# A change to a kernel

A Trainium2 kernel in Tile for eight cores. Each change is traced through the code before it is run; then its result is given, and at the end why.

## The inputs

From the reference program:

~~~python
D_MODEL = 1024
BATCH = 1
SEQ = 1024
DEPTH = 2
D_MIX = D_MODEL
CONV_WIDTH = D_MIX // 4
CONV_GROUPS = 4
CONV_K = 31
MLA_HEADS = 8
MLA_NOPE = 64
MLA_ROPE = 32
MLA_QK = MLA_NOPE + MLA_ROPE
MLA_V = 64
MLA_WIDTH = MLA_HEADS * MLA_V
Q_LORA = 768
KV_LORA = 256
ROPE_THETA = 10000.0
Q_BLOCK = 128
SG_WIDTH = D_MIX - CONV_WIDTH - MLA_WIDTH
SG_HEADS = 4
SG_HEAD_DIM = SG_WIDTH // SG_HEADS
SG_CHUNK = 128
IN_SIZES = (CONV_WIDTH, CONV_WIDTH, CONV_WIDTH,
            Q_LORA, KV_LORA, MLA_ROPE, MLA_WIDTH,
            SG_WIDTH, SG_WIDTH, SG_WIDTH)
IN_COLS = 3 * CONV_WIDTH + Q_LORA + KV_LORA + MLA_ROPE + MLA_WIDTH + 3 * SG_WIDTH
EPS = 1e-6
kernel_name = 'hybrid_conv_mla_sgu_parallel_heads'
_drawn_inputs = setup_float32
def setup_float32(seed: int = 0) -> dict:
    key = jax.random.key(0)
    ks = jax.random.split(key, 24)
    f32 = jnp.float32
    def nrm(k, shape, scale):
        return jax.random.normal(k, shape, f32) * scale
    def gain(k, shape):
        return 1.0 + 0.02 * jax.random.normal(k, shape, f32)
    L = DEPTH
    return {
        'x': jax.random.normal(ks[0], (BATCH, SEQ, D_MODEL), f32),
        'norm_g': gain(ks[1], (L, D_MODEL)),
        'w_in': nrm(ks[2], (L, D_MODEL, IN_COLS), D_MODEL ** -0.5),
        'conv_w': nrm(ks[3], (L, CONV_K, CONV_WIDTH), CONV_K ** -0.5),
        'conv_b': nrm(ks[4], (L, CONV_WIDTH), 0.01),
        'conv_ln_g': gain(ks[5], (L, CONV_WIDTH)),
        'conv_ln_b': nrm(ks[6], (L, CONV_WIDTH), 0.01),
        'conv_pw_w': nrm(ks[7], (L, CONV_WIDTH, CONV_WIDTH), CONV_WIDTH ** -0.5),
        'conv_pw_b': nrm(ks[8], (L, CONV_WIDTH), 0.01),
        'q_norm_g': gain(ks[9], (L, Q_LORA)),
        'w_uq': nrm(ks[10], (L, Q_LORA, MLA_HEADS * MLA_QK), Q_LORA ** -0.5),
        'kv_norm_g': gain(ks[11], (L, KV_LORA)),
        'w_ukv': nrm(ks[12], (L, KV_LORA, MLA_HEADS * (MLA_NOPE + MLA_V)), KV_LORA ** -0.5),
        'qk_q_g': gain(ks[13], (L, MLA_QK)),
        'qk_k_g': gain(ks[14], (L, MLA_QK)),
        'sg_ln_g': gain(ks[15], (L, SG_WIDTH)),
        'sg_ln_b': nrm(ks[16], (L, SG_WIDTH), 0.01),
        'sg_w': nrm(ks[17], (L, SG_HEADS, SG_CHUNK, SG_CHUNK), SG_CHUNK ** -0.5),
        'sg_b': 1.0 + nrm(ks[18], (L, SG_HEADS, SG_CHUNK), 0.1),
        'branch_norm_g': gain(ks[19], (L, D_MIX)),
        'w_out': nrm(ks[20], (L, D_MIX, D_MODEL), D_MIX ** -0.5),
    }
def setup_float32(seed=0):
    import zlib
    import numpy as np
    out = dict(_drawn_inputs(seed))
    spreads = {}
    factors = {'conv_b': 5.094,
     'conv_ln_g': 4.318,
     'conv_ln_b': 8.0,
     'conv_pw_b': 5.572,
     'q_norm_g': 4.163,
     'qk_q_g': 4.172,
     'qk_k_g': 4.588,
     'sg_ln_g': 8.0,
     'sg_ln_b': 27.406,
     'branch_norm_g': 2.699}
    for name, (base, spread) in spreads.items():
        noise = np.random.default_rng([zlib.crc32(name.encode()), seed]).standard_normal(out[name].shape)
        drawn = base * np.exp(spread * noise) if base else spread * noise
        out[name] = __import__('jax').numpy.asarray(drawn.astype(out[name].dtype))
    for name, factor in factors.items():
        out[name] = (out[name] * factor).astype(out[name].dtype)
    return out
def setup_inputs():
    return {k: jnp.asarray(v).astype(jnp.bfloat16) for k, v in setup_float32(0).items()}
~~~

## The kernel

This version passes the check below. Parts that the changes do not touch are left out, as marked.

~~~python
import math
import numpy as np
# ... lines 3 to 8 stand in the diff
AF = mybir.ActivationFunctionType
ALU = mybir.AluOpType
AX = mybir.AxisListType
GROUPS = [list(range(8))]
# ... lines 13 to 18 left out
def _tables():
# ... lines 20 to 22 left out
    cs = np.concatenate([np.cos(ang), np.sin(ang)], axis=1).astype(np.float32)
    ident = np.eye(128, dtype=np.float32)
# ... lines 25 to 27 left out
    tri = (i[:, None] <= i[None, :]).astype(np.float32)
    cb = np.concatenate([ident, mq, mk, tri], axis=1).astype(ml_dtypes.bfloat16)
    blk = np.zeros((4, 256), np.float32)
    for g in range(4):
        blk[g, g * 64:(g + 1) * 64] = 1.0
    return cs, cb, blk.astype(ml_dtypes.bfloat16)
def kernel(tc, ins, outs):
    nc = tc.nc
    V, S, G, PE = nc.vector, nc.scalar, nc.gpsimd, nc.tensor
# ... lines 37 to 39 left out
    blk_d = nc.inline_tensor(blk_np, name="const_blk")
    pid_sp = nc.sync.partition_id()
    pid_v = nc.vector.partition_id()
    import contextlib
    with contextlib.ExitStack() as es:
        cp = es.enter_context(tc.sbuf_pool(name="const", bufs=1))
        wp = es.enter_context(tc.sbuf_pool(name="wts", bufs=1))
# ... lines 47 to 53 left out
        def fl(shape=(128, 512), dt=F32):
            _n[0] += 1
            return pp.tile(list(shape), dt, tag="fl", bufs=2, name=f"fl{_n[0]}")
        def tp(shape=(128, 1024), dt=HF):
# ... lines 58 to 62 left out
        x_sb = ap.tile([128, 1024], BF, tag="xbf", name="x_in")
        nc.sync.dma_start(out=x_sb[:], in_=ins["x"][0])
        cb = cp.tile([128, 512], BF, name="cb")
        nc.scalar.dma_start(out=cb[:], in_=cb_d[:, :])
# ... lines 67 to 79 stand in the diff
            t = wp.tile([128, 8, n], BF, tag=name, name=f"{name}_{l}")
            ks = 8 // split
            for s in range(split):
# ... lines 83 to 143 stand in the diff
        eps = cp.tile([128, 1], F32, name="eps")
        V.memset(eps[:], EPS)
# ... lines 146 to 196 stand in the diff
            res = []
            for m, b in outs_:
                o = sm(n)
                if b is None:
                    S.activation(o[:], L[:], AF.Exp, scale=m)
                else:
                    S.activation(o[:], L[:], AF.Exp, scale=m, bias=b)
                res.append(o)
            return L, res
        def sigm(in_, n, scale, name, dt=F32):
            e = ap.tile([128, n], F32, tag=f"sg{n}", bufs=2, name=name)
            S.activation(e[:], in_, AF.Exp, scale=scale)
            S.activation(e[:], e[:], AF.Ln, bias=1.0)
            S.activation(e[:], e[:], AF.Exp, scale=-1.0)
            return e
        kvsrc = ap.tile([128, 8, 192], HF, name="kvsrc")
        qsrc = ap.tile([128, 8, 128], HF, name="qsrc")
        G.memset(qsrc[96:128], 0.0)
        G.memset(kvsrc[96:128, :, 0:128], 0.0)
        G.memset(kvsrc[96:97, :, 0:128], 1.0)
        def a2a(dst, src, stream, pat="R p S f -> S p R f", rep=False):
            with tc.collective(replica_groups=GROUPS, shared_outs=[dst], sems=1, stream=stream) as cc:
                (recv,) = cc.sems
                kw = {"repeat": pat} if rep else {"rearrange": pat}
                inc = cc.remote_dma_broadcast_einops(dst, src, remote_sem=recv, **kw)
                cc.wait_inc(recv, inc, acquire=[dst])
        class St:
            pass
        def tok_bc(ap_, n, m):
# ... lines 226 to 245 stand in the diff
            L, (rstd, rstd2) = rs(ssx[:], 1, 1.0 / 1024, [(-0.5, None), (-1.0, None)])
            nhL, nrstd = sm(), sm()
            G.tensor_scalar(out=nhL[:], in0=L[:], scalar1=-0.5, scalar2=None, op0=ALU.mult)
            G.tensor_scalar(out=nrstd[:], in0=rstd[:], scalar1=-1.0, scalar2=None, op0=ALU.mult)
            def f_aag():
                z.pa = fl()
                for k in range(8):
                    PE.matmul(z.pa[:], hT[:, k, :], w["aag"][:, k, :], start=(k == 0), stop=(k == 7))
                sa = sigm(z.pa[:, 256:512], 256, nrstd[:], f"sa{l}")
                z.u = ap.tile([128, 256], HF, tag="u", name=f"u{l}")
                V.scalar_tensor_tensor(out=z.u[:], in0=z.pa[:, 0:256], scalar=rstd[:], in1=sa[:], op0=ALU.mult, op1=ALU.mult)
            def f_uT():
                put = fl((128, 8, 128), HF)
                for c in range(2):
                    PE.transpose(put[:, c, :], z.u[:, c * 128:(c + 1) * 128], idh)
                z.ub = ap.tile([128, 2, 160], HF, tag="ub", name=f"ub{l}")
                V.tensor_copy(z.ub[:, :, 30:158], put[:, 0:2, :])
                hs = ap.tile([128, 2, 32], HF, tag="hs", name=f"hs{l}")
                G.memset(hs[:], 0.0)
                G.tensor_copy(out=hs[:, :, 0:30], in_=z.ub[:, :, 128:158])
                hd = ap.tile([128, 9, 64], HF, tag="hd", name=f"hd{l}")
                G.memset(hd[:, 0, :], 0.0)
                a2a(hd[:, 1:9, :], hs[:].rearrange("p a b -> p (a b)"), f"h{l}", pat="R p f -> S p R f", rep=True)
                V.tensor_copy(z.ub[:, :, 0:30],
                              hd[:, bass.ds(pid_v, 1), :].rearrange("p o (a b) -> p (o a) b", a=2)[:, :, 0:30])
            def f_uv():
                z.puv = fl()
                for k in range(8):
                    PE.matmul(z.puv[:], hT[:, k, :], w["uv"][:, k, :], start=(k == 0), stop=(k == 7))
                gsq = ap.tile([128, 512], F32, tag="gsq", name=f"gsq{l}")
                S.activation(gsq[:], z.puv[:], AF.Square, scale=rstd[:])
                V.tensor_scalar(out=gsq[:], in0=gsq[:], scalar1=2 * 0.7978845608 * 0.044715, scalar2=2 * 0.7978845608,
                                op0=ALU.mult, op1=ALU.add)
# ... lines 279 to 282 left out
                bn, mv = sm(6), sm(2)
                V.bn_stats(bn[:], z.gu[:, 256:512])
                V.bn_aggr(mv[:], bn[:])
                _, (rsg,) = rs(mv[:, 1:2], 1, 1.0, [(-0.5, None)])
# ... lines 287 to 294 stand in the diff
                    PE.matmul(pz[:, 0:256], hT[:, k, :], w["zc"][:, k, :], start=(k == 0), stop=(k == 7))
                for k in range(8):
                    PE.matmul(pz[:, 256:512], hT[:, k, :], w["zs"][:, k, :], start=(k == 0), stop=(k == 7))
                sz = sigm(pz[:], 512, nrstd[:], f"sz{l}")
                z.gz = ap.tile([128, 512], HF, tag="gz", name=f"gz{l}")
                V.scalar_tensor_tensor(out=z.gz[:], in0=pz[:], scalar=rstd[:], in1=sz[:], op0=ALU.mult, op1=ALU.mult)
            def f_zm():
                pzm = fl()
                for k in range(8):
                    PE.matmul(pzm[:], hT[:, k, :], w["zm"][:, k, :], start=(k == 0), stop=(k == 7))
                szm = sigm(pzm[:], 512, nrstd[:], f"szm{l}")
                z.gm = ap.tile([128, 512], HF, tag="gm", name=f"gm{l}")
                V.scalar_tensor_tensor(out=z.gm[:], in0=pzm[:], scalar=rstd[:], in1=szm[:], op0=ALU.mult, op1=ALU.mult)
# ... lines 308 to 316 stand in the diff
                sss = sm()
                S.activation(junk[:, 0:256], ys[:], AF.Square, accum_out=sss[:])
                _, (r_s,) = rs(sss[:], 1, 1.0 / 256, [(-0.5, None)])
                z.ysn = ap.tile([128, 256], HF, tag="ysn", name=f"ysn{l}")
                V.tensor_scalar(out=z.ysn[:], in0=ys[:], scalar1=r_s[:], scalar2=None, op0=ALU.mult)
            def f_ysT():
# ... lines 323 to 329 stand in the diff
                    z.pcv = fl()
# ... lines 331 to 337 stand in the diff
                    V.bn_aggr(mv2[:], bn2[:])
                    _, (rcl,) = rs(mv2[:, 1:2], 1, 1.0, [(-0.5, None)])
                    z.cn = ap.tile([128, 256], HF, tag="cn", name=f"cn{l}")
                    V.tensor_scalar(out=z.cn[:], in0=z.pcv[:, 0:256], scalar1=mv2[:, 0:1], scalar2=rcl[:],
                                    op0=ALU.subtract, op1=ALU.mult)
            def f_cnT():
                pct = fl((128, 8, 128), HF)
                for c in range(2):
# ... lines 346 to 353 stand in the diff
                V.tensor_tensor(out=z.csl[:].rearrange("p a b -> p (a b)"), in0=clf, in1=scl[:], op=ALU.mult)
            def f_pw():
# ... lines 356 to 362 stand in the diff
                S.activation(junk[:, 256:512], yc[:], AF.Square, accum_out=ssc[:])
                _, (r_c,) = rs(ssc[:], 1, 1.0 / 256, [(-0.5, None)])
                z.ycn = ap.tile([128, 256], HF, tag="ycn", name=f"ycn{l}")
                V.tensor_scalar(out=z.ycn[:], in0=yc[:], scalar1=r_c[:], scalar2=None, op0=ALU.mult)
            def f_ycT():
# ... lines 368 to 394 stand in the diff
                    PE.matmul(pk[:, c * 128:(c + 1) * 128], w["kv"][:, k, c * 128:(c + 1) * 128], hT[:, k, :],
                              start=(k == 0), stop=(k == 7))
            for k in range(8):
# ... lines 398 to 410 stand in the diff
            cqg = ap.tile([128, 6, 128], HF, tag="cqg", name=f"cqg{l}")
            cqs = ap.tile([128, 6, 128], HF, tag="cqs", name=f"cqs{l}")
            pss = cr()
            for i in range(2):
                pq = cr((128, 3, 128))
                for cc_ in range(3):
                    c = 3 * i + cc_
# ... lines 418 to 424 stand in the diff
                PE.matmul(pss[:, 0:1], cks[:, k, :], ones[:, 0:1], start=(k == 0), stop=(k == 1))
            pkn = cr((128, 8, 64))
            pv = cr((128, 8, 64))
            uk = w["ukv"][:].rearrange("p k (h d) -> p k h d", h=8)
            for k in range(2):
                PE.matmul(pkn[:], ckg[:, k, :], uk[:, k, :, 0:64], start=(k == 0), stop=(k == 1))
            for k in range(2):
                PE.matmul(pv[:], ckg[:, k, :], uk[:, k, :, 64:128], start=(k == 0), stop=(k == 1))
            Lkv, lnskv, skv, skv2 = sm(), sm(), sm(), sm()
            S.activation(Lkv[:], pss[:, 0:1], AF.Ln, bias=eps[:], scale=rstd2[:])
            V.tensor_scalar(out=lnskv[:], in0=Lkv[:], scalar1=-0.5, scalar2=nhL[:], op0=ALU.mult, op1=ALU.add)
            S.activation(skv[:], lnskv[:], AF.Exp)
            S.activation(skv2[:], lnskv[:], AF.Exp, scale=2.0)
            ksq = ap.tile([128, 8, 64], F32, tag="ksq", name=f"ksq{l}")
            S.activation(ksq[:], pkn[:], AF.Square)
            kss, krb, ssk = sm(8), sm(), sm(8)
            V.tensor_reduce(out=kss[:], in_=ksq[:], axis=AX.X, op=ALU.add)
            G.tensor_tensor(out=krb[:], in0=krss[:], in1=rstd2[:], op=ALU.mult)
            V.tensor_scalar(out=ssk[:], in0=kss[:], scalar1=skv2[:], scalar2=krb[:], op0=ALU.mult, op1=ALU.add)
            _, (fk, krs) = rs(ssk[:], 8, 1.0 / 96, [(-0.5, lnskv[:]), (-0.5, nhL[:])])
            kf = ap.tile([128, 8, 96], HF, tag="kf", name=f"kf{l}")
            V.tensor_tensor(out=kf[:, :, 0:64], in0=pkn[:], in1=tok_bc(fk[:], 8, 64), op=ALU.mult)
            V.tensor_tensor(out=kf[:, :, 64:96], in0=kr[:].unsqueeze(1).to_broadcast([128, 8, 32]), in1=tok_bc(krs[:], 8, 32),
                            op=ALU.mult)
            S.activation(kvsrc[:, :, 128:192], pv[:], AF.Copy, scale=skv[:])
            for k in range(6):
                PE.matmul(pss[:, 1:2], cqs[:, k, :], ones[:, 0:1], start=(k == 0), stop=(k == 5))
            lnsq, Lq, sq2 = sm(), sm(), sm()
            S.activation(Lq[:], pss[:, 1:2], AF.Ln, bias=eps[:], scale=rstd2[:])
            V.tensor_scalar(out=lnsq[:], in0=Lq[:], scalar1=-0.5, scalar2=nhL[:], op0=ALU.mult, op1=ALU.add)
            S.activation(sq2[:], lnsq[:], AF.Exp, scale=2.0)
            fill("afterkv")
            qf = ap.tile([128, 8, 96], HF, tag="qf", name=f"qf{l}")
            qss = sm(8)
            pqs = []
            for i in range(2):
                pq = cr((128, 4, 96))
                for k in range(6):
                    PE.matmul(pq[:], cqg[:, k, :], w["uq"][:, k, 384 * i:384 * i + 384], start=(k == 0), stop=(k == 5))
                qsq = ap.tile([128, 4, 96], F32, tag="qsq", bufs=2, name=f"qsq{l}{i}")
                S.activation(qsq[:], pq[:], AF.Square, scale=96.0 ** -0.5)
                V.tensor_reduce(out=qss[:, 4 * i:4 * i + 4], in_=qsq[:], axis=AX.X, op=ALU.add)
                pqs.append(pq)
            ptk = tp((128, 8, 128))
# ... lines 469 to 474 stand in the diff
            _, (fq,) = rs(qss[:], 8, sq2[:], [(-0.5, lnsq[:])])
            for i in range(2):
                V.tensor_tensor(out=qf[:, 4 * i:4 * i + 4], in0=pqs[i][:], in1=tok_bc(fq[:, 4 * i:4 * i + 4], 4, 96), op=ALU.mult)
# ... lines 478 to 494 stand in the diff
            mbs, pts, po_t = {}, {}, {}
            def a_S(i):
                nk = (i + 1) * 128
                nt = (nk + 511) // 512
                mb = sm(1, HF)
                mx = sm(2)
                for t in range(nt):
                    wd = min(512, nk - 512 * t)
                    ps = cr()
                    dg = (t == nt - 1)
                    PE.matmul(ps[:, 0:wd].rearrange("p (a b) -> p a b", b=128), qd[0:96, i, :],
                              kvd[0:96, 4 * t:4 * t + wd // 128, 0:128], start=True, stop=not dg)
                    if dg:
                        PE.matmul(ps[:, wd - 128:wd], ident, mq, start=False, stop=True)
# ... lines 509 to 515 left out
            def a_M(i):
                pm = tp((128, 512), F32)
                PE.matmul(pm[96:97, 0:128], mbs[i][:], idh[:], start=True, stop=True)
                S.activation(qd[96:97, i, :], pm[96:97, 0:128], AF.Copy)
            def a_T(i):
                pT = ap.tile([128, 8, 128], HF, tag="pT", bufs=3, name=f"pT{l}{i}")
                pts[i] = pT
                for t in range((i + 4) // 4):
                    nb = min(4, i + 1 - 4 * t)
                    st = cr()
                    for j in range(4 * t, 4 * t + nb):
                        o = st[:, (j - 4 * t) * 128:(j - 4 * t + 1) * 128]
                        PE.matmul(o, kvd[0:97, j, 0:128], qd[0:97, i, :], start=True, stop=(j != i))
                        if j == i:
                            PE.matmul(o, ident, mk, start=False, stop=True)
                    S.activation(pT[:, 4 * t:4 * t + nb, :], st[:, 0:nb * 128].rearrange("p (a b) -> p a b", b=128), AF.Exp)
            def a_V(i):
                g = i // 4
                if g not in po_t:
                    po_t[g] = cr((128, 4, 65))
                po = po_t[g]
                for j in range(i + 1):
                    PE.matmul(po[:, i % 4, :], pts[i][:, j, :], kvd[:, j, 128:193], start=(j == 0), stop=(j == i))
# ... lines 539 to 545 stand in the diff
                fill(s)
                if 0 <= s - 2 < 8:
                    a_T(order[s - 2])
                if 0 <= s - 1 < 8:
                    a_M(order[s - 1])
                if 0 <= s - 3 < 8:
# ... lines 552 to 557 stand in the diff
            ssm = sm()
            S.activation(junk[:, 512:1024], ym[:], AF.Square, accum_out=ssm[:])
            _, (r_m,) = rs(ssm[:], 1, 1.0 / 512, [(-0.5, None)])
# ... lines 561 to 568 stand in the diff
                    PE.matmul(po[:], z.yT[:, k, :], w["out"][:, k, n * 512:(n + 1) * 512], start=(j == 0), stop=(j == 3))
# ... lines 570 to 584 stand in the diff
~~~

## The check

Each version is built for the chip and then run in the instruction-level simulator with its race detector on. The run must end, and the outputs must be finite and agree with the reference within bounds. A version can fail by a data race, a semaphore race, a deadlock, NaN or inf, wrong values, a read of memory that it has not written, or a refusal by the build. The simulator fills memory that was never written with NaN and refuses most reads of bytes that still belong to an earlier tile. Tile gives a tile its slot at its first write; tiles of one tag take their slots in the order in which the code first writes them, while other ready work may be reordered; a deadlock over slots is found when the kernel is built.

## Change 1, to the kernel above

~~~diff
--- before.py
+++ after.py
@@ -3,6 +3,8 @@
 import ml_dtypes
 from concourse import mybir
 import concourse.bass as bass
+from concourse.replica_groups import get_dma_mask_from_physical, logical_to_physical_core_id
+from concourse.libnrt import PhysicalAddress
 BF = mybir.dt.bfloat16
 HF = mybir.dt.float16
 F32 = mybir.dt.float32
@@ -67,13 +69,15 @@
         ident, mq, mk, tri = (cb[:, i * 128:(i + 1) * 128] for i in range(4))
         cs = cp.tile([128, 32], F32, name="cs")
         blk = cp.tile([4, 256], BF, name="blk")
-        last = []
+        last, gate = [], [None]
+        DATA = mybir.DependencyInfo(mybir.DependencyClass.Sync, mybir.DependencyReason.DATA)
         def wload(out, in_):
             d = nc.sync.dma_start(out=out, in_=in_)
             if len(last) >= 3:
-                tc.add_manual_dep(d.ins, last[-3].ins.name,
-                                  mybir.DependencyInfo(mybir.DependencyClass.Sync, mybir.DependencyReason.DATA),
-                                  reason="throttle")
+                tc.add_manual_dep(d.ins, last[-3].ins.name, DATA, reason="throttle")
+            if gate[0] is not None:
+                tc.add_manual_dep(d.ins, gate[0].ins.name, DATA, reason="gate")
+                gate[0] = None
             last.append(d)
         w_in = ins["w_in"]
         def win(l, name, c0, n, split=1):
@@ -83,61 +87,66 @@
                 wload(t[:, s * ks:(s + 1) * ks, :],
                       w_in[l, s * ks * 128:(s + 1) * ks * 128, c0:c0 + n].rearrange("(k p) n -> p k n", p=128))
             return t
-        small_w = {}
-        def load_small(l):
-            q = nc.scalar
-            R = cp.tile([92, 128], BF, name=f"R{l}")
-            V.memset(R[64:92], 0.0)
-            q.dma_start(out=R[0:8], in_=ins["norm_g"][l].rearrange("(a b) -> a b", b=128))
-            q.dma_start(out=R[8:14], in_=ins["q_norm_g"][l].rearrange("(a b) -> a b", b=128))
-            q.dma_start(out=R[14:16], in_=ins["kv_norm_g"][l].rearrange("(a b) -> a b", b=128))
-            q.dma_start(out=R[16:24], in_=ins["branch_norm_g"][l].rearrange("(a b) -> a b", b=128))
-            q.dma_start(out=R[24:26], in_=ins["conv_ln_g"][l].rearrange("(a b) -> a b", b=128))
-            q.dma_start(out=R[26:28], in_=ins["conv_ln_b"][l].rearrange("(a b) -> a b", b=128))
-            q.dma_start(out=R[28:90], in_=ins["conv_w"][l].rearrange("k (c b) -> (k c) b", b=128))
-            q.dma_start(out=R[90:91, 0:96], in_=ins["qk_q_g"][l:l + 1, :])
-            q.dma_start(out=R[91:92, 0:96], in_=ins["qk_k_g"][l:l + 1, :])
-            gb = cp.tile([128, 64], BF, name=f"gb{l}")
-            q.dma_start(out=gb[:, 0:32], in_=ins["qk_q_g"][l:l + 1, 64:96].to_broadcast([128, 32]))
-            q.dma_start(out=gb[:, 32:64], in_=ins["qk_k_g"][l:l + 1, 64:96].to_broadcast([128, 32]))
-            sgw = cp.tile([128, 4, 128], BF, name=f"sgw{l}")
-            q.dma_start(out=sgw[:], in_=ins["sg_w"][l].rearrange("g t s -> t g s"))
-            sgb = cp.tile([4, 128], BF, name=f"sgb{l}")
-            q.dma_start(out=sgb[:], in_=ins["sg_b"][l])
-            sgl = cp.tile([128, 2, 256], BF, name=f"sgl{l}")
-            q.dma_start(out=sgl[:, 0], in_=ins["sg_ln_g"][l:l + 1, :].to_broadcast([128, 256]))
-            q.dma_start(out=sgl[:, 1], in_=ins["sg_ln_b"][l:l + 1, :].to_broadcast([128, 256]))
-            cbias = cp.tile([1, 512], BF, name=f"cbias{l}")
-            q.dma_start(out=cbias[:, 0:256], in_=ins["conv_b"][l:l + 1, :])
-            q.dma_start(out=cbias[:, 256:512], in_=ins["conv_pw_b"][l:l + 1, :])
-            small_w[l] = (R, gb, sgw, sgb, sgl, cbias)
-        def load_big(l):
-            w = {}
-            w["kv"] = win(l, "wkv", 1536, 288)
-            for i in range(3):
-                w[f"cq{i}"] = win(l, f"wcq{i}", 768 + 256 * i, 256)
-            w["ukv"] = wp.tile([128, 2, 1024], BF, tag="wukv", name=f"wukv_{l}")
-            wload(w["ukv"][:], ins["w_ukv"][l].rearrange("(k p) n -> p k n", p=128))
-            w["uq"] = wp.tile([128, 6, 768], BF, tag="wuq", name=f"wuq_{l}")
-            for s in range(2):
-                wload(w["uq"][:, 3 * s:3 * s + 3], ins["w_uq"][l, 384 * s:384 * s + 384].rearrange("(k p) n -> p k n", p=128))
-            w["aag"] = win(l, "waag", 0, 512, 2)
-            w["uv"] = win(l, "wuv", 2336, 512, 2)
-            w["zc"] = win(l, "wzc", 512, 256)
-            w["zs"] = win(l, "wzs", 2848, 256)
-            w["zm"] = win(l, "wzm", 1824, 512, 2)
-            w["pw"] = wp.tile([128, 2, 256], BF, tag="wpw", name=f"wpw_{l}")
-            wload(w["pw"][:], ins["conv_pw_w"][l].rearrange("(k p) n -> p k n", p=128))
-            w["out"] = wp.tile([128, 8, 1024], BF, tag="wout", name=f"wout_{l}")
-            for k0, k1 in ((0, 2), (6, 8), (2, 4), (4, 6)):
-                wload(w["out"][:, k0:k1], ins["w_out"][l, k0 * 128:k1 * 128].rearrange("(k p) n -> p k n", p=128))
-            return w
-        load_small(0)
-        load_small(1)
+        W = [{}, {}]
+        def load(l, *names):
+            w = W[l]
+            for nm in names:
+                if nm == "kv":
+                    w["kv"] = win(l, "wkv", 1536, 288)
+                elif nm.startswith("cq"):
+                    w[nm] = win(l, "w" + nm, 768 + 256 * int(nm[2]), 256)
+                elif nm == "ukv":
+                    w["ukv"] = wp.tile([128, 2, 1024], BF, tag="wukv", name=f"wukv_{l}")
+                    wload(w["ukv"][:], ins["w_ukv"][l].rearrange("(k p) n -> p k n", p=128))
+                elif nm == "uq":
+                    w["uq"] = wp.tile([128, 6, 768], BF, tag="wuq", name=f"wuq_{l}")
+                    for s in range(2):
+                        wload(w["uq"][:, 3 * s:3 * s + 3],
+                              ins["w_uq"][l, 384 * s:384 * s + 384].rearrange("(k p) n -> p k n", p=128))
+                elif nm == "pw":
+                    w["pw"] = wp.tile([128, 2, 256], BF, tag="wpw", name=f"wpw_{l}")
+                    wload(w["pw"][:], ins["conv_pw_w"][l].rearrange("(k p) n -> p k n", p=128))
+                elif nm == "out":
+                    w["out"] = wp.tile([128, 8, 1024], BF, tag="wout", name=f"wout_{l}")
+                    for k0, k1 in ((0, 2), (6, 8), (2, 4), (4, 6)):
+                        wload(w["out"][:, k0:k1], ins["w_out"][l, k0 * 128:k1 * 128].rearrange("(k p) n -> p k n", p=128))
+                else:
+                    c0, n, sp_ = {"aag": (0, 512, 2), "uv": (2336, 512, 2), "zc": (512, 256, 1), "zs": (2848, 256, 1),
+                                  "zm": (1824, 512, 2)}[nm]
+                    w[nm] = win(l, "w" + nm, c0, n, sp_)
+        def rows(nm):
+            return ins[nm].rearrange("l (a b) -> (l a) b", b=128)
+        Ra = cp.tile([32, 128], BF, name="Ra")
+        nc.scalar.dma_start(out=Ra[0:16], in_=rows("norm_g"))
+        nc.scalar.dma_start(out=Ra[16:28], in_=rows("q_norm_g"))
+        nc.scalar.dma_start(out=Ra[28:32], in_=rows("kv_norm_g"))
+        load(0, "kv")
         nc.sync.dma_start(out=cs[:], in_=cs_d[bass.ds(pid_sp * 128, 128), :])
-        nc.sync.dma_start(out=blk[:], in_=blk_d[:, :])
-        W = [load_big(0)]
-        W.append(load_big(1))
+        Rb = cp.tile([28, 128], BF, name="Rb")
+        V.memset(Rb[:], 0.0)
+        gq = nc.gpsimd
+        gq.dma_start(out=Rb[24:26, 0:96], in_=ins["qk_q_g"][:, :])
+        gq.dma_start(out=Rb[26:28, 0:96], in_=ins["qk_k_g"][:, :])
+        gq.dma_start(out=Rb[0:16], in_=rows("branch_norm_g"))
+        gq.dma_start(out=Rb[16:20], in_=rows("conv_ln_g"))
+        gq.dma_start(out=Rb[20:24], in_=rows("conv_ln_b"))
+        gb = cp.tile([128, 2, 2, 32], BF, name="gb")
+        for j, nm in enumerate(("qk_q_g", "qk_k_g")):
+            gq.dma_start(out=gb[:, j], in_=ins[nm][:, 64:96].unsqueeze(0).to_broadcast([128, 2, 32]))
+        Rc = cp.tile([124, 128], BF, name="Rc")
+        gq.dma_start(out=Rc[:], in_=ins["conv_w"].rearrange("l k (c b) -> (l k c) b", b=128))
+        sgw = cp.tile([128, 8, 128], BF, name="sgw")
+        gq.dma_start(out=sgw[:], in_=ins["sg_w"].rearrange("l g t s -> t (l g) s"))
+        gq.dma_start(out=blk[:], in_=blk_d[:, :])
+        sgb = cp.tile([4, 2, 128], BF, name="sgb")
+        gq.dma_start(out=sgb[:], in_=ins["sg_b"].rearrange("l g t -> g l t"))
+        sgl = cp.tile([128, 2, 2, 256], BF, name="sgl")
+        for j, nm in enumerate(("sg_ln_g", "sg_ln_b")):
+            gq.dma_start(out=sgl[:, j], in_=ins[nm][:, :].unsqueeze(0).to_broadcast([128, 2, 256]))
+        cbias = cp.tile([1, 2, 2, 256], BF, name="cbias")
+        for j, nm in enumerate(("conv_b", "conv_pw_b")):
+            gq.dma_start(out=cbias[:, j], in_=ins[nm][:, :].unsqueeze(0))
+        load(0, "cq0", "cq1", "cq2", "ukv", "uq", "aag")
         S.preload_act_table_set("natural_log_exp_and_others")
         idh = cp.tile([128, 128], HF, name="idh")
         V.tensor_copy(idh[:], ident)
@@ -146,51 +155,53 @@
         ones = cp.tile([128, 128], BF, name="ones")
         V.memset(ones[:], 1.0)
         SC = 96.0 ** -0.5
-        prep = {}
-        def prepare(l):
-            R, gb, sgw, sgb, sgl, cbias = small_w[l]
+        gla = cp.tile([128, 32], F32, name="gla")
+        glb = cp.tile([128, 28], F32, name="glb")
+        glc = cp.tile([128, 124], F32, name="glc")
+        rt = [cp.tile([128, 4, 32], F32, name=f"rt{l}") for l in range(2)]
+        rtb = [cp.tile([128, 2, 32], HF, name=f"rtb{l}") for l in range(2)]
+        qsc = [cp.tile([128, 1], F32, name=f"qsc{l}") for l in range(2)]
+        gbc = [cp.tile([128, 16, 128], HF, name=f"gbc{l}") for l in range(2)]
+        wT = cp.tile([128, 8, 128], BF, name="wT")
+        diags = [wp.tile([128, 2, 32, 128], BF, tag=f"diag{l}", name=f"diag{l}") for l in range(2)]
+        def prep_a():
             gt = fl((128, 1024), BF)
-            PE.transpose(gt[:, 0:92], R[:, :], ident[0:92, 0:92])
-            gl = cp.tile([128, 92], F32, name=f"gl{l}")
-            V.tensor_copy(gl[:], gt[:, 0:92])
-            qsc = cp.tile([128, 1], F32, name=f"qsc{l}")
-            V.memset(qsc[:], SC)
-            V.scalar_tensor_tensor(out=qsc[0:64], in0=gl[0:64, 90:91], scalar=SC, in1=gl[0:64, 91:92],
-                                   op0=ALU.mult, op1=ALU.mult)
-            rt = cp.tile([128, 4, 32], F32, name=f"rt{l}")
-            c_, s_ = cs[:, 0:16], cs[:, 16:32]
-            for j in range(2):
-                g1, g2 = gb[:, 32 * j:32 * j + 16], gb[:, 32 * j + 16:32 * j + 32]
-                G.tensor_tensor(out=rt[:, 2 * j, 0:16], in0=g1, in1=c_, op=ALU.mult)
-                G.tensor_tensor(out=rt[:, 2 * j, 16:32], in0=g2, in1=c_, op=ALU.mult)
-                G.tensor_tensor(out=rt[:, 2 * j + 1, 0:16], in0=g2, in1=s_, op=ALU.mult)
-                G.tensor_scalar(out=rt[:, 2 * j + 1, 0:16], in0=rt[:, 2 * j + 1, 0:16], scalar1=-1.0, scalar2=None,
-                                op0=ALU.mult)
-                G.tensor_tensor(out=rt[:, 2 * j + 1, 16:32], in0=g1, in1=s_, op=ALU.mult)
-            rtb = cp.tile([128, 2, 32], HF, name=f"rtb{l}")
-            G.tensor_copy(out=rtb[:], in_=rt[:, 0:2, :])
-            wt = fl((128, 4, 128), BF)
-            for h in range(4):
+            PE.transpose(gt[:, 0:32], Ra[:, :], ident[0:32, 0:32])
+            V.tensor_copy(gla[:], gt[:, 0:32])
+        def prep_b():
+            gt = fl((128, 1024), BF)
+            PE.transpose(gt[:, 0:28], Rb[:, :], ident[0:28, 0:28])
+            V.tensor_copy(glb[:], gt[:, 0:28])
+            for l in range(2):
+                V.memset(qsc[l][:], SC)
+                V.scalar_tensor_tensor(out=qsc[l][0:64], in0=glb[0:64, 24 + l:25 + l], scalar=SC,
+                                       in1=glb[0:64, 26 + l:27 + l], op0=ALU.mult, op1=ALU.mult)
+                c_, s_ = cs[:, 0:16], cs[:, 16:32]
+                for j in range(2):
+                    g1, g2 = gb[:, j, l, 0:16], gb[:, j, l, 16:32]
+                    G.tensor_tensor(out=rt[l][:, 2 * j, 0:16], in0=g1, in1=c_, op=ALU.mult)
+                    G.tensor_tensor(out=rt[l][:, 2 * j, 16:32], in0=g2, in1=c_, op=ALU.mult)
+                    G.tensor_tensor(out=rt[l][:, 2 * j + 1, 0:16], in0=g2, in1=s_, op=ALU.mult)
+                    G.tensor_scalar(out=rt[l][:, 2 * j + 1, 0:16], in0=rt[l][:, 2 * j + 1, 0:16], scalar1=-1.0, scalar2=None,
+                                    op0=ALU.mult)
+                    G.tensor_tensor(out=rt[l][:, 2 * j + 1, 16:32], in0=g1, in1=s_, op=ALU.mult)
+                G.tensor_copy(out=rtb[l][:], in_=rt[l][:, 0:2, :])
+        def bc_in(l, part):
+            src = gla[:, 8 * l:8 * l + 8] if part == 0 else glb[:, 8 * l:8 * l + 8]
+            G.tensor_copy(out=gbc[l][:, 8 * part:8 * part + 8], in_=src.unsqueeze(2).to_broadcast([128, 8, 128]))
+        def prep_c():
+            gt = fl((128, 1024), BF)
+            PE.transpose(gt[:, 0:124], Rc[:, :], ident[0:124, 0:124])
+            V.tensor_copy(glc[:], gt[:, 0:124])
+        def prep_w():
+            wt = fl((128, 8, 128), BF)
+            for h in range(8):
                 PE.transpose(wt[:, h, :], sgw[:, h, :], ident)
-            wT = cp.tile([128, 4, 128], BF, name=f"wT{l}")
-            V.tensor_tensor(out=wT[:], in0=wt[:], in1=tri.unsqueeze(1).to_broadcast([128, 4, 128]), op=ALU.mult)
-            gbc = cp.tile([128, 16, 128], HF, name=f"gbc{l}")
-            for d0, j0 in ((0, 0), (8, 16)):
-                (V if l == 0 else G).tensor_copy(out=gbc[:, d0:d0 + 8],
-                                                 in_=gl[:, j0:j0 + 8].unsqueeze(2).to_broadcast([128, 8, 128]))
-            prep[l] = (gl, qsc, rt, rtb, wT, gbc)
-        diags = {}
-        def diag_ops(l, ks, eng):
-            gl = prep[l][0]
-            if l not in diags:
-                diags[l] = wp.tile([128, 2, 32, 128], BF, tag=f"diag{l}", name=f"diag{l}")
-            dg = diags[l]
-            for c, k in ks:
-                sc = gl[:, 28 + 2 * k + c:29 + 2 * k + c]
-                if eng is S:
-                    S.activation(dg[:, c, k, :], ident, AF.Copy, scale=sc)
-                else:
-                    eng.tensor_scalar(out=dg[:, c, k, :], in0=ident, scalar1=sc, scalar2=None, op0=ALU.mult)
+            V.tensor_tensor(out=wT[:], in0=wt[:], in1=tri.unsqueeze(1).to_broadcast([128, 8, 128]), op=ALU.mult)
+        def diag_tt(l, c, k0, k1, eng):
+            sc = glc[:, 62 * l:62 * l + 62].rearrange("p (k c) -> p c k", c=2)[:, c, k0:k1]
+            eng.tensor_tensor(out=diags[l][:, c, k0:k1, :], in0=ident.unsqueeze(1).to_broadcast([128, k1 - k0, 128]),
+                              in1=sc.unsqueeze(2).to_broadcast([128, k1 - k0, 128]), op=ALU.mult)
         def rs(in_, n, scale, outs_):
             L = sm(n)
             S.activation(L[:], in_, AF.Ln, bias=eps[:], scale=scale)
@@ -226,20 +237,15 @@
             return ap_.unsqueeze(2).to_broadcast([128, n, m])
         def layer(l, x_cur, place):
             w = W[l]
-            gl, qsc, rt, rtb, wT, gbc = prep[l]
-            sgb, sgl, cbias = small_w[l][3:6]
             z = St()
-            xb = x_cur
-            if l:
-                xb = ap.tile([128, 1024], HF, tag="xb", name=f"xb{l}")
-                for n in range(2):
-                    S.activation(xb[:, n * 512:(n + 1) * 512], x_cur[:, n * 512:(n + 1) * 512], AF.Copy)
             xt = tp((128, 8, 128), BF if l == 0 else HF)
             hT = ap.tile([128, 8, 128], HF, tag="hT", name=f"hT{l}")
             for n in range(2):
                 for k in range(4 * n, 4 * n + 4):
-                    PE.transpose(xt[:, k, :], xb[:, k * 128:(k + 1) * 128], ident if l == 0 else idh)
-                V.tensor_tensor(out=hT[:, 4 * n:4 * n + 4], in0=xt[:, 4 * n:4 * n + 4], in1=gbc[:, 4 * n:4 * n + 4], op=ALU.mult)
+                    PE.transpose(xt[:, k, :], x_cur[:, k * 128:(k + 1) * 128], ident if l == 0 else idh)
+                V.tensor_tensor(out=hT[:, 4 * n:4 * n + 4], in0=xt[:, 4 * n:4 * n + 4],
+                                in1=tok_bc(gla[:, 4 * n:4 * n + 4], 4, 128) if l == 0 else gbc[l][:, 4 * n:4 * n + 4],
+                                op=ALU.mult)
             junk = ap.tile([128, 1024], BF, tag="junk", name=f"junk{l}")
             ssx = sm()
             S.activation(junk[:], x_cur[:], AF.Square, accum_out=ssx[:])
@@ -287,8 +293,8 @@
                 z.vn = ap.tile([128, 256], HF, tag="vn", name=f"vn{l}")
                 V.tensor_scalar(out=z.vn[:], in0=z.gu[:, 256:512], scalar1=mv[:, 0:1], scalar2=rsg[:],
                                 op0=ALU.subtract, op1=ALU.mult)
-                V.tensor_tensor(out=z.vn[:], in0=z.vn[:], in1=sgl[:, 0], op=ALU.mult)
-                V.tensor_tensor(out=z.vn[:], in0=z.vn[:], in1=sgl[:, 1], op=ALU.add)
+                V.tensor_tensor(out=z.vn[:], in0=z.vn[:], in1=sgl[:, 0, l], op=ALU.mult)
+                V.tensor_tensor(out=z.vn[:], in0=z.vn[:], in1=sgl[:, 1, l], op=ALU.add)
             def f_zz():
                 pz = fl()
                 for k in range(8):
@@ -308,9 +314,9 @@
             z.yT = ap.tile([128, 8, 128], HF, tag="yT", name=f"yT{l}")
             def f_mix():
                 pmx = fl()
-                PE.matmul(pmx[:, 0:256], sgb[:, :], blk[:, :], start=True, stop=False)
+                PE.matmul(pmx[:, 0:256], sgb[:, l, :], blk[:, :], start=True, stop=False)
                 for h in range(4):
-                    PE.matmul(pmx[:, h * 64:(h + 1) * 64], wT[:, h, :], z.vn[:, h * 64:(h + 1) * 64], start=False, stop=(h == 3))
+                    PE.matmul(pmx[:, h * 64:(h + 1) * 64], wT[:, 4 * l + h, :], z.vn[:, h * 64:(h + 1) * 64], start=False, stop=(h == 3))
                 G.tensor_tensor(out=z.gu[:, 0:256], in0=z.gu[:, 0:256], in1=z.gz[:, 256:512], op=ALU.mult)
                 ys = ap.tile([128, 256], F32, tag="ys", name=f"ys{l}")
                 V.tensor_tensor(out=ys[:], in0=z.gu[:, 0:256], in1=pmx[:, 0:256], op=ALU.mult)
@@ -323,7 +329,7 @@
                 pys = fl((128, 8, 128), HF)
                 for c in range(2):
                     PE.transpose(pys[:, c, :], z.ysn[:, c * 128:(c + 1) * 128], idh)
-                V.tensor_tensor(out=z.yT[:, 6:8], in0=pys[:, 0:2], in1=gbc[:, 14:16], op=ALU.mult)
+                V.tensor_tensor(out=z.yT[:, 6:8], in0=pys[:, 0:2], in1=gbc[l][:, 14:16], op=ALU.mult)
             def f_conv(c, last=False):
                 dg = diags[l]
                 if c == 0:
@@ -331,7 +337,7 @@
                 o = z.pcv[:, c * 128:(c + 1) * 128]
                 for k in range(31):
                     PE.matmul(o, z.ub[:, c, k:k + 128], dg[:, c, k, :], start=(k == 0), stop=False)
-                PE.matmul(o, ones[0:1, :], cbias[:, c * 128:(c + 1) * 128], start=False, stop=True)
+                PE.matmul(o, ones[0:1, :], cbias[:, 0, l, c * 128:(c + 1) * 128], start=False, stop=True)
                 if c == 1:
                     bn2, mv2 = sm(6), sm(2)
                     V.bn_stats(bn2[:], z.pcv[:, 0:256])
@@ -346,8 +352,8 @@
                     PE.transpose(pct[:, c, :], z.cn[:, c * 128:(c + 1) * 128], idh)
                 cl = ap.tile([128, 2, 128], F32, tag="cl", name=f"cl{l}")
                 for c in range(2):
-                    V.tensor_scalar(out=cl[:, c, :], in0=pct[:, c, :], scalar1=gl[:, 24 + c:25 + c],
-                                    scalar2=gl[:, 26 + c:27 + c], op0=ALU.mult, op1=ALU.add)
+                    V.tensor_scalar(out=cl[:, c, :], in0=pct[:, c, :], scalar1=glb[:, 16 + 2 * l + c:17 + 2 * l + c],
+                                    scalar2=glb[:, 20 + 2 * l + c:21 + 2 * l + c], op0=ALU.mult, op1=ALU.add)
                 clf = cl[:].rearrange("p a b -> p (a b)")
                 scl = sigm(clf, 256, -1.0, f"scl{l}")
                 z.csl = ap.tile([128, 2, 128], HF, tag="csl", name=f"csl{l}")
@@ -356,7 +362,7 @@
                 ppw = fl()
                 for c in range(2):
                     PE.matmul(ppw[:, 0:256], z.csl[:, c, :], w["pw"][:, c, :], start=(c == 0), stop=False)
-                PE.matmul(ppw[:, 0:256], ones[0:1, :], cbias[:, 256:512], start=False, stop=True)
+                PE.matmul(ppw[:, 0:256], ones[0:1, :], cbias[:, 1, l, :], start=False, stop=True)
                 yc = ap.tile([128, 256], F32, tag="yc", name=f"yc{l}")
                 V.tensor_tensor(out=yc[:], in0=ppw[:, 0:256], in1=z.gz[:, 0:256], op=ALU.mult)
                 ssc = sm()
@@ -368,27 +374,29 @@
                 pyc = fl((128, 8, 128), HF)
                 for c in range(2):
                     PE.transpose(pyc[:, c, :], z.ycn[:, c * 128:(c + 1) * 128], idh)
-                V.tensor_tensor(out=z.yT[:, 0:2], in0=pyc[:, 0:2], in1=gbc[:, 8:10], op=ALU.mult)
+                V.tensor_tensor(out=z.yT[:, 0:2], in0=pyc[:, 0:2], in1=gbc[l][:, 8:10], op=ALU.mult)
             z.xp = ap.tile([128, 1024], F32, tag="xp", name=f"xp{l}")
             def f_po(n):
                 po = fl()
                 for j, k in enumerate((6, 7, 0, 1)):
                     PE.matmul(po[:], z.yT[:, k, :], w["out"][:, k, n * 512:(n + 1) * 512], start=(j == 0), stop=(j == 3))
                 V.tensor_tensor(out=z.xp[:, n * 512:(n + 1) * 512], in0=po[:], in1=x_cur[:, n * 512:(n + 1) * 512], op=ALU.add)
-            def f_prep():
-                prepare(1)
-            def f_dgA():
-                diag_ops(1, [(0, k) for k in range(31)], S)
-            def f_dgP():
-                diag_ops(1, [(1, k) for k in range(12)], G)
-            def f_dgP2():
-                diag_ops(1, [(1, k) for k in range(12, 31)], G)
+            def f_late():
+                prep_w()
+                for ll in range(2):
+                    bc_in(ll, 1)
+                bc_in(1, 0)
+            def f_dg():
+                for c in range(2):
+                    for k in range(0, 31, 8):
+                        diag_tt(1, c, k, min(k + 8, 31), G)
             F = dict(aag=f_aag, uT=f_uT, uv=f_uv, zz=f_zz, zm=f_zm, mix=f_mix, ysT=f_ysT, cv0=lambda: f_conv(0),
                      cv1=lambda: f_conv(1), cnT=f_cnT, pw=f_pw, ycT=f_ycT, po0=lambda: f_po(0), po1=lambda: f_po(1),
-                     prep=f_prep, dgA=f_dgA, dgP=f_dgP, dgP2=f_dgP2)
+                     late=f_late, dg=f_dg)
             def fill(pos):
-                for nme in place.get(pos, ()):
-                    F[nme]()
+                with tc.high_priority(offset=-FILL):
+                    for nme in place.get(pos, ()):
+                        F[nme]()
             pk = cr()
             for c in range(2):
                 for k in range(8):
@@ -398,13 +406,13 @@
                 PE.matmul(pk[:, 256:288], hT[:, k, :], w["kv"][:, k, 256:288], start=(k == 0), stop=(k == 7))
             ckg = ap.tile([128, 2, 128], HF, tag="ckg", name=f"ckg{l}")
             cks = ap.tile([128, 2, 128], HF, tag="cks", name=f"cks{l}")
-            V.tensor_tensor(out=ckg[:], in0=pk[:, 0:256].rearrange("p (a b)->p a b", a=2), in1=tok_bc(gl[:, 14:16], 2, 128),
+            V.tensor_tensor(out=ckg[:], in0=pk[:, 0:256].rearrange("p (a b)->p a b", a=2), in1=tok_bc(gla[:, 28 + 2 * l:30 + 2 * l], 2, 128),
                             op=ALU.mult)
             S.activation(cks[:].rearrange("p a b -> p (a b)"), pk[:, 0:256], AF.Square, scale=1.0 / 16)
             kr, krt, krj = sm(32), sm(32), sm(32)
-            V.tensor_tensor(out=krt[:, 0:16], in0=pk[:, 272:288], in1=rt[:, 3, 0:16], op=ALU.mult)
-            V.tensor_tensor(out=krt[:, 16:32], in0=pk[:, 256:272], in1=rt[:, 3, 16:32], op=ALU.mult)
-            V.tensor_tensor(out=kr[:], in0=pk[:, 256:288], in1=rt[:, 2, :], op=ALU.mult)
+            V.tensor_tensor(out=krt[:, 0:16], in0=pk[:, 272:288], in1=rt[l][:, 3, 0:16], op=ALU.mult)
+            V.tensor_tensor(out=krt[:, 16:32], in0=pk[:, 256:272], in1=rt[l][:, 3, 16:32], op=ALU.mult)
+            V.tensor_tensor(out=kr[:], in0=pk[:, 256:288], in1=rt[l][:, 2, :], op=ALU.mult)
             G.tensor_tensor(out=kr[:], in0=kr[:], in1=krt[:], op=ALU.add)
             krss = sm()
             S.activation(krj[:], pk[:, 256:288], AF.Square, accum_out=krss[:])
@@ -418,7 +426,7 @@
                     wq, co = w[f"cq{c // 2}"], (c % 2) * 128
                     for k in range(8):
                         PE.matmul(pq[:, cc_, :], wq[:, k, co:co + 128], hT[:, k, :], start=(k == 0), stop=(k == 7))
-                V.tensor_tensor(out=cqg[:, 3 * i:3 * i + 3], in0=pq[:], in1=tok_bc(gl[:, 8 + 3 * i:11 + 3 * i], 3, 128),
+                V.tensor_tensor(out=cqg[:, 3 * i:3 * i + 3], in0=pq[:], in1=tok_bc(gla[:, 16 + 6 * l + 3 * i:19 + 6 * l + 3 * i], 3, 128),
                                 op=ALU.mult)
                 S.activation(cqs[:, 3 * i:3 * i + 3], pq[:], AF.Square, scale=768.0 ** -0.5)
             for k in range(2):
@@ -469,6 +477,8 @@
             for h in range(8):
                 PE.transpose(ptk[0:96, h, :], kf[:, h, :], idh)
             S.activation(kvsrc[0:96, :, 0:128], ptk[0:96], AF.Copy)
+            if l == 0:
+                load(0, "uv")
             kvd = ap.tile([128, 8, 256], HF, tag="kvd", name=f"kvd{l}")
             G.memset(kvd[:, :, 192:193], 1.0)
             a2a(kvd[:, :, 0:192], kvsrc[:], f"kv{l}")
@@ -478,17 +488,22 @@
             t2 = ap.tile([128, 8, 32], HF, tag="t2", name=f"t2{l}")
             def hb(t, a, b):
                 return t[:, a:b].unsqueeze(1).to_broadcast([128, 8, b - a])
-            V.tensor_tensor(out=t2[:, :, 0:16], in0=qf[:, :, 80:96], in1=hb(rtb[:, 1, :], 0, 16), op=ALU.mult)
-            V.tensor_tensor(out=t2[:, :, 16:32], in0=qf[:, :, 64:80], in1=hb(rtb[:, 1, :], 16, 32), op=ALU.mult)
-            V.tensor_tensor(out=qf[:, :, 64:96], in0=qf[:, :, 64:96], in1=hb(rtb[:, 0, :], 0, 32), op=ALU.mult)
+            V.tensor_tensor(out=t2[:, :, 0:16], in0=qf[:, :, 80:96], in1=hb(rtb[l][:, 1, :], 0, 16), op=ALU.mult)
+            V.tensor_tensor(out=t2[:, :, 16:32], in0=qf[:, :, 64:80], in1=hb(rtb[l][:, 1, :], 16, 32), op=ALU.mult)
+            V.tensor_tensor(out=qf[:, :, 64:96], in0=qf[:, :, 64:96], in1=hb(rtb[l][:, 0, :], 0, 32), op=ALU.mult)
             V.tensor_tensor(out=qf[:, :, 64:96], in0=qf[:, :, 64:96], in1=t2[:], op=ALU.add)
             fill("afteruq")
             ptq = tp((128, 8, 128))
             for h in range(8):
                 PE.transpose(ptq[0:96, h, :], qf[:, h, :], idh)
-            V.tensor_scalar(out=qsrc[0:96], in0=ptq[0:96], scalar1=qsc[0:96], scalar2=None, op0=ALU.mult)
+            gate[0] = V.tensor_scalar(out=qsrc[0:96], in0=ptq[0:96], scalar1=qsc[l][0:96], scalar2=None, op0=ALU.mult)
             qd = ap.tile([128, 8, 128], HF, tag="qd", name=f"qd{l}")
             a2a(qd[:], qsrc[:], f"q{l}")
+            if l == 0:
+                load(0, "zc", "zs", "zm", "pw", "out")
+                load(1, "kv", "cq0", "cq1", "cq2")
+            else:
+                load(1, "pw", "out")
             fill("afterqT")
             osrc = ap.tile([128, 8, 64], HF, tag="osrc", name=f"osrc{l}")
             order = list(range(7, -1, -1))
@@ -539,7 +554,7 @@
                 if i % 4 == 0:
                     ri = sm(4)
                     V.reciprocal(ri[:], po[:, :, 64])
-                    V.tensor_tensor(out=osrc[:, 4 * g:4 * g + 4, :], in0=po[:, :, 0:64], in1=tok_bc(ri[:], 4, 64), op=ALU.mult)
+                    gate[0] = V.tensor_tensor(out=osrc[:, 4 * g:4 * g + 4, :], in0=po[:, :, 0:64], in1=tok_bc(ri[:], 4, 64), op=ALU.mult)
             for s in range(11):
                 if s < 8:
                     a_S(order[s])
@@ -552,6 +567,8 @@
                     a_V(order[s - 3])
             od = ap.tile([128, 8, 64], HF, tag="od", name=f"od{l}")
             a2a(od[:], osrc[:], f"o{l}")
+            if l == 0:
+                load(1, "ukv", "uq", "aag", "uv", "zc", "zs", "zm")
             fill("after")
             ym = ap.tile([128, 512], HF, tag="ym", name=f"ym{l}")
             V.tensor_tensor(out=ym[:], in0=od[:].rearrange("p a b -> p (a b)"), in1=z.gm[:], op=ALU.mult)
@@ -561,8 +578,8 @@
             pym = tp((128, 8, 128))
             for c in range(4):
                 PE.transpose(pym[:, c, :], ym[:, c * 128:(c + 1) * 128], idh)
-            V.tensor_tensor(out=z.yT[:, 2:6], in0=pym[:, 0:4], in1=gbc[:, 10:14], op=ALU.mult)
-            xn = ap.tile([128, 1024], F32 if l == 0 else BF, tag="xf" if l == 0 else "xbf", name=f"xn{l}")
+            V.tensor_tensor(out=z.yT[:, 2:6], in0=pym[:, 0:4], in1=gbc[l][:, 10:14], op=ALU.mult)
+            xn = ap.tile([128, 1024], HF if l == 0 else BF, tag="xf" if l == 0 else "xbf", name=f"xn{l}")
             for n in range(2):
                 po = cr()
                 for j, k in enumerate(range(2, 6)):
@@ -570,15 +587,31 @@
                 V.scalar_tensor_tensor(out=xn[:, n * 512:(n + 1) * 512], in0=po[:], scalar=r_m[:],
                                        in1=z.xp[:, n * 512:(n + 1) * 512], op0=ALU.mult, op1=ALU.add)
             return xn
-        PL0 = {"afterqT": ["aag", "uT"], 0: ["prep"], 1: ["uv", "dgP"], 3: ["zz"], 4: ["cv0"], 5: ["mix"], 6: ["cv1"], 8: ["zm"],
-               10: ["cnT", "ysT"], "after": ["dgA", "dgP2", "pw", "ycT", "po0", "po1"]}
-        PL1 = {"afterkv": ["aag"], "afteruq": ["uv", "uT"], "afterqT": ["zz"], 1: ["zm"], 2: ["mix"], 3: ["cv0"], 5: ["cv1"],
+        FILL = 400
+        PL0 = {"afteruq": ["aag", "uT"], "afterqT": ["late"], 1: ["uv"], 3: ["zz"], 4: ["cv0"], 5: ["mix"], 6: ["cv1"], 7: ["zm"],
+               8: ["cnT", "ysT"], 9: ["pw"], 10: ["dg"], "after": ["ycT", "po0", "po1"]}
+        PL1 = {"afteruq": ["aag", "uT"], "afterqT": ["uv"], 0: ["zz"], 1: ["zm"], 2: ["mix"], 3: ["cv0"], 5: ["cv1"],
                6: ["ysT"], 8: ["cnT"], 10: ["pw"], "after": ["ycT", "po0", "po1"]}
         with tc.manual_schedule(engines={mybir.EngineType.PE}):
-            prepare(0)
-            diag_ops(0, [(c, k) for c in range(2) for k in range(31)], V)
+            prep_a()
+            prep_b()
+            prep_c()
+            with tc.high_priority(offset=-300):
+                for k in range(0, 31, 8):
+                    diag_tt(0, 0, k, min(k + 8, 31), V)
+                    diag_tt(0, 1, k, min(k + 8, 31), G)
             x1 = layer(0, x_sb, PL0)
             xo = layer(1, x1, PL1)
         xg = wp.tile([128, 8, 1024], BF, tag="diag0", name="xg")
-        a2a(xg[:], xo[:], "fin", pat="R p f -> S p R f", rep=True)
+        with tc.collective(replica_groups=GROUPS, shared_outs=[xg[:]], sems=1, stream="fin") as cc:
+            (recv,) = cc.sems
+            for arm in tc.SwitchCoreId([mybir.EngineType.Pool], n=256):
+                r = arm.logical % 8
+                base = arm.logical - r
+                phys = [logical_to_physical_core_id(base + i, arm.node_id_4) for i in range(8)]
+                masks = [get_dma_mask_from_physical(p, phys[0]) for p in phys]
+                pa = PhysicalAddress.from_phys(phys[0], node_id=arm.node_id_4)
+                cc.remote_dma(xg[:, r, :], xo[:], remote_sem=recv, pid=pa.pnc, routing_id=pa.rid, dma_engine_mask=masks[r])
+                if r == 0:
+                    cc.wait_inc(recv, sum(bin(m).count("1") for m in masks), acquire=[xg[:]])
         nc.sync.dma_start(out=outs[0][0].rearrange("(r p) f -> p r f", p=128), in_=xg[:])
~~~

### Trace

1. The hunks in order:
- Imports add a mask helper, a core-id helper and `PhysicalAddress`.
- `wload` gains a `gate` dependency.
- `load_small`/`load_big` become `load(l, *names)`, with the same `wp` tags.
- The small weights of both layers are packed into `Ra`, `Rb`, `Rc`, `gb`, `sgw`, `sgb`, `sgl`, `cbias`.
- `prepare` becomes `prep_a/b/c/w`, `bc_in` and `diag_tt`.
- `layer` drops `xb` and indexes the packed tables. The layer 0 result `xn` becomes HF.
- `fill` runs at lowered priority, and `PL0`/`PL1` move.
- The final all-gather into `xg` (tag `diag0`) becomes per-core `remote_dma`.

2. Do the packed rows match their readers?
- `Ra`: norm_g is 2*8 = 16 rows (0:16), q_norm_g 2*6 = 12 (16:28), kv_norm_g 2*2 = 4 (28:32). The reads are `gla[:, 16 + 6 * l + 3 * i:19 + ...]`, reaching 25:28 at l=1, i=1, and `28 + 2 * l:30 + 2 * l`, reaching 30:32.
- `Rb`: branch rows are 8l..8l+7, conv_ln_g 16+2l+c, conv_ln_b 20+2l+c, the q gain 24+l and the k gain 26+l. The readers use exactly these.
- Columns 96:128 of rows 24:28 are covered by `V.memset(Rb[:], 0.0)` before the DMAs.
- `Rc`: row 62l + 2k + c, 124 rows. `diag_tt` takes 62l:62l+62 as `(k c)` and selects c.
- The taps go 0:8, 8:16, 16:24, 24:31, and `f_conv` reads k = 0..30. Closed.

3. Are the other packed shapes legal?
- `gb[:, j]` is [128,2,32], from a (2,32) slice broadcast to that shape. The reads `gb[:, j, l, 0:16]` follow it.
- `cbias[:, 0, l, c*128:...]` is [1,128] against `ones[0:1, :]`.
- `sgb[:, l, :]` is [4,128] against `blk` [4,256].
- `sgw` and `wT` hold heads 4l+h.
- The `prep_w` output of 8*128 BF elements is 2048 bytes, exactly one PSUM bank, which the Trainium skill gives as 2 KiB. Transpose counts 32, 28, 124 and 128 are even, so every two-byte pair fills an aligned word.
- G touches only SBUF in `bc_in`, in the rotary tables and in `diag_tt`. Closed.

4. Is any table read before it is written? `gbc[0][:, 0:8]` is never filled, but layer 0 uses `tok_bc(gla[:, 4 * n:4 * n + 4], 4, 128) if l == 0`. `gbc[1]` part 0 and both part 1 tables come from `f_late` at `afterqT` of layer 0. The first readers are `f_ysT` at position 8 and layer 1. `wT` comes from the same fill, before `mix` at 5. `diags[1]` is built at 10 in layer 0 and read in layer 1. Closed.

5. Can the weight slots lock? Every `wp` tag touched has one slot.
- Layer 0: `aag` is loaded at the start and read at `afteruq`. `uv` is issued after `ptk` and read at 1. `zc`, `zs`, `zm`, `pw`, `out` are issued after the q exchange and read at 3, 7, 9 and `after`.
- `load(1, "kv", "cq0", "cq1", "cq2")` replaces tiles whose readers are traced above it.
- `load(1, "ukv", "uq", "aag", "uv", "zc", "zs", "zm")` follows the s loop, so `zm` at 7 is the last old reader.
- `load(1, "pw", "out")` is in layer 1, after `f_pw` at 9 and the output matmuls of layer 0.
- No old-weight load waits behind a new one on the sync queue. Closed.

6. Can the gate form a cycle? The first gate is the `qsrc` write, consumed by the `zc` load. It needs kv, cq, ukv, uq and, by PE's written order, aag, none behind that load. In the s loop i = 4 sets the gate and i = 0 overwrites it, then `load(1, "ukv", ...)` consumes it. That `osrc` write reads only attention data. Layer 1 repeats the pattern with `pw`. Closed.

7. Do the moved fills break the two `fl` slots? `pa`, `put`, `wt`, `puv` and `pz` each finish in their own function. `pcv` lives from 4 to 6 with only `pmx` between, so two slots serve. `pzm` at 7 and `pct` at 8 follow the `cn` write. In `PL1`, `pcv` spans 3 to 5 with no other fill at 4. PE follows its written order. The `sm` and `tp` bodies are left out. Closed on the printed lines.

8. Is HF for `xn` safe? Layer 1 transposes `x_cur` HF into `xt` HF with `idh`. Previously an HF copy fed the same transposes. The Square and `f_po` now see an 11-bit significand, small beside the bf16 output. Closed.

9. Who writes `xg`? Arm r sends with `cc.remote_dma(xg[:, r, :], xo[:], ...)`. The target is fixed by `pa = PhysicalAddress.from_phys(phys[0], ...)`, so r = 0, 3 and 7 all write core 0's `xg`, at rows 0, 3 and 7. Core 0 receives all eight blocks. The wait sums the mask bits of all eight senders, which agrees with each sender using `masks[r]`. On core 0 every byte of `xg` has a writer and a wait.

10. Who writes `xg` on cores 1 to 7? The destination core is the same in every arm, so nothing arrives there. The old line was `a2a(xg[:], xo[:], "fin", pat="R p f -> S p R f", rep=True)`, which filled all cores. The removed waits matter too: `if r == 0:` leaves arms 1..7 with no `wait_inc` and no acquire.

11. Does any line keep those cores from reading `xg`? `nc.sync.dma_start(out=outs[0][0].rearrange(...), in_=xg[:])` stands outside the arms, so all eight cores run it. On core 3, for example, it reads 128 x 8 x 1024 bf16, 16 KiB per partition, none of it written as `xg`.

12. What are those bytes? The tile has `tag="diag0"`, one slot, previously `diags[0]` with 2*32*128*2 = 16384 bytes per partition. The tap-31 column was never written at all, since the loops stop at 31, and it overlaps `xg` bytes. So the read meets another tile's bytes, and in the tap-31 gaps bytes that no diagonal write reached. The check names both conditions. Could `shared_outs=[xg[:]]` count as the write? It declares an output but moves no data.

13. Could core 0 race with late readers of `diag0`? The collective names `xg` as a shared output, as the old gather did. Its ready handshake is builder behaviour not shown, so no fault is claimed.

14. Ranking: the compute changes close. The fault met first is the store of `xg` on cores 1 to 7, certain on every schedule if those cores' reads are checked. If only core 0 were checked, the version would pass, and no printed line says so. If stale reads were let through, wrong or non-finite outputs on those cores would be next. The forecast is a refused read of memory that still holds the diagonal tile.

Verdict before the run: it reads memory that it has not written, or goes out of bounds (chance of passing: 42 in 100).

### Result

The version read memory that it had not written, or went out of bounds.

~~~text
concourse.bass_interp.WorkerFailure: Worker process crashed during simulation: 2 (exit code 1), 3 (exit code 1), 4 (exit code 1), 5 (exit code 1), 6 (exit code 1), 7 (exit code 1), 8 (exit code 1)
Worker 2 raised RuntimeError: Attempt to read data for sbuf tensor xg_1734 (id: 275) accessed memory that's potentially conflicting with
- diag0_182 (line 166, id: 40)
(The other workers' errors are in this exception's `raised`, and on stderr.)
~~~

## Trying a fix

Steps 10 to 12 found this. Workers 2 to 8 are likely cores 1 to 7; `xg_1734` meets `diag0_182` in the shared slot. So that every core that stores `xg` receives all eight blocks and waits, the `fin` broadcast returns in place of the sends fixed on `phys[0]`.

~~~diff
--- before.py
+++ after.py
@@ -604,14 +604,4 @@
             xo = layer(1, x1, PL1)
         xg = wp.tile([128, 8, 1024], BF, tag="diag0", name="xg")
-        with tc.collective(replica_groups=GROUPS, shared_outs=[xg[:]], sems=1, stream="fin") as cc:
-            (recv,) = cc.sems
-            for arm in tc.SwitchCoreId([mybir.EngineType.Pool], n=256):
-                r = arm.logical % 8
-                base = arm.logical - r
-                phys = [logical_to_physical_core_id(base + i, arm.node_id_4) for i in range(8)]
-                masks = [get_dma_mask_from_physical(p, phys[0]) for p in phys]
-                pa = PhysicalAddress.from_phys(phys[0], node_id=arm.node_id_4)
-                cc.remote_dma(xg[:, r, :], xo[:], remote_sem=recv, pid=pa.pnc, routing_id=pa.rid, dma_engine_mask=masks[r])
-                if r == 0:
-                    cc.wait_inc(recv, sum(bin(m).count("1") for m in masks), acquire=[xg[:]])
+        a2a(xg[:], xo[:], "fin", pat="R p f -> S p R f", rep=True)
         nc.sync.dma_start(out=outs[0][0].rearrange("(r p) f -> p r f", p=128), in_=xg[:])
~~~

The broadcast pushes each `xo` block to all eight cores, and `acquire=[dst]` makes each store of `xg` wait for the full count. The packed tables, gated loads, moved fills and HF result stay. The same call with the same shapes passed before the change. The remaining risk is a fault behind the stopped read: wrong values from the packed tables, or a race after the reordering. The closed steps of the trace make that small. Chance of passing: 87 in 100.

The patched version passed the check.

The run confirms that the restored broadcast ends the refused read and that no second fault shows; the patched version was not run on a chip. The patch cures the fault on the seven cores that met it. Only worker 2's error is printed; that the other six workers met the same read follows from the code. It gives up the change's sends to one core and leaves their imports unused. A store on core 0 alone would be another repair; no run tried it.

## Why change 1 failed

The rule, from the section on the check and from the message, is that most reads of bytes that still belong to an earlier tile are refused, this store's among them. Before the change the `fin` call of `a2a` protected the store: each core's `xg` received every block, and `acquire=[dst]` made that core's store wait for the count. The missing waits in the other arms are not the fault, because for a reader after the join the count is padded.

On a chip the failing version's store would, from the code, copy old diagonal bytes into seven outputs without stopping, and the first core's result is unaffected; not run. With only the first core's output used, this is the checker's objection.

The trace in hindsight. Steps 10 to 12 decided it, with step 9's single destination. Recounted: 8\*1024\*2 = 16384 bytes per partition, equal to 2\*32\*128\*2.

Step 10 is false in "The removed waits matter too": the join pads the other arms, and nothing arrives there to wait for.

Step 14 left open whether the seven cores are checked: their reads are. Whether their output values are compared stays open, since the patched version gives all cores the gathered result.

Step 13's handshake rested on unseen builder behaviour, and the patched version's pass does not test the direct sends. Step 7 leaned on partly omitted bodies; that pass shows no fault there in the simulator only.

To carry over. When an all-to-all gather becomes a push to fewer cores, check which cores still run the later read of the destination tile, and whether each of them still has writes that cover all the bytes it reads, in a reused slot or a fresh one.
